# A change to a kernel

A Trainium2 kernel in raw Bass. Each change is traced through the code before it is run; then its result is given, and at the end why.

## The inputs

From the reference program:

~~~python
D_MODEL = 1024
BATCH = 1
SEQ = 128
DEPTH = 1
DEC_BATCH = 1
DEC_SEQ = 512
PAST_LEN = 128
GRID_W = 64
RMS_EPS = 1e-6
DN_HEADS = 8
DN_DK = 128
DN_DV = 128
DN_WK = DN_HEADS * DN_DK
DN_WV = DN_HEADS * DN_DV
DN_CONV = 3
DN_CHUNK = 64
NA_HEADS = 8
NA_HD = 64
NA_W = NA_HEADS * NA_HD
NA_KR = 8
NA_KC = 16
NA_QCB = 16
NA_SLAB = 32
NA_NCB = GRID_W // NA_QCB
FFN_HIDDEN = -(-8 * D_MODEL // (3 * 256)) * 256
OFF_Z = 2 * DN_WK + DN_WV
OFF_BETA = OFF_Z + DN_WV
OFF_A = OFF_BETA + 2 * DN_HEADS
OFF_NA = OFF_A + 2 * DN_HEADS
OFF_GATE = OFF_NA + 3 * NA_W
N_IN = OFF_GATE + 2 * D_MODEL
kernel_name = 'hybrid_deltanet_natten_dit_step'
_drawn_inputs = setup_inputs
def setup_inputs(seed: int = 0) -> dict:
    key = jax.random.key(seed)
    ks = jax.random.split(key, 26)
    f32 = jnp.float32
    D = D_MODEL
    def nrm(k, shape, s):
        return jax.random.normal(k, shape, f32) * s
    dt = jnp.exp(jax.random.uniform(ks[13], (DEPTH, 2, DN_HEADS), f32, math.log(1e-3), math.log(1e-1)))
    return {
        'x_prompt': nrm(ks[0], (BATCH, SEQ, D), 1.0),
        'x_sample': nrm(ks[1], (DEC_BATCH, DEC_SEQ, D), 1.0),
        'c': nrm(ks[2], (DEC_BATCH, D), 1.0),
        'cache_na_k': nrm(ks[3], (DEC_BATCH, DEPTH, PAST_LEN, NA_HEADS, NA_HD), 1.0),
        'cache_na_v': nrm(ks[4], (DEC_BATCH, DEPTH, PAST_LEN, NA_HEADS, NA_HD), 1.0),
        'state_dn': nrm(ks[5], (DEC_BATCH, DEPTH, 2, DN_HEADS, DN_DK, DN_DV), DN_DK ** -0.5),
        'c_ctx': nrm(ks[6], (D,), 1.0),
        'w_ada': nrm(ks[7], (DEPTH, D, 6 * D), 0.5 * D ** -0.5),
        'b_ada': nrm(ks[8], (DEPTH, 6 * D), 0.02),
        'norm1_g': 1.0 + nrm(ks[9], (DEPTH, D), 0.02),
        'w_in': nrm(ks[10], (DEPTH, D, N_IN), D ** -0.5),
        'dn_conv': nrm(ks[11], (DEPTH, DN_CONV, 2 * DN_WK + DN_WV), DN_CONV ** -0.5),
        'dn_a_log': jnp.log(jax.random.uniform(ks[12], (DEPTH, 2, DN_HEADS), f32, 1.0, 16.0)),
        'dn_dt_bias': dt + jnp.log(-jnp.expm1(-dt)),
        'dn_norm_g': 1.0 + nrm(ks[14], (DEPTH, DN_DV), 0.02),
        'w_pa': nrm(ks[15], (DEPTH, DN_WV, D), DN_WV ** -0.5),
        'na_qnorm_g': 1.0 + nrm(ks[16], (DEPTH, NA_HD), 0.02),
        'na_knorm_g': 1.0 + nrm(ks[17], (DEPTH, NA_HD), 0.02),
        'na_rpb': nrm(ks[18], (DEPTH, NA_HEADS, 2 * NA_KR - 1, 2 * NA_KC - 1), 0.1),
        'w_pb': nrm(ks[19], (DEPTH, NA_W, D), NA_W ** -0.5),
        'w_out': nrm(ks[20], (DEPTH, D, D), D ** -0.5),
        'norm2_g': 1.0 + nrm(ks[21], (DEPTH, D), 0.02),
        'ffn_w1': nrm(ks[22], (DEPTH, D, FFN_HIDDEN), D ** -0.5),
        'ffn_w3': nrm(ks[23], (DEPTH, D, FFN_HIDDEN), D ** -0.5),
        'ffn_w2': nrm(ks[24], (DEPTH, FFN_HIDDEN, D), FFN_HIDDEN ** -0.5),
    }
def setup_inputs(seed=0):
    import zlib
    import numpy as np
    out = dict(_drawn_inputs(seed))
    spreads = {}
    factors = {'cache_na_k': 5.32,
     'cache_na_v': 3.913,
     'state_dn': 6.653,
     'dn_norm_g': 26.873,
     'na_qnorm_g': 8.0,
     'na_knorm_g': 8.21,
     'na_rpb': 64.0,
     'norm2_g': 8.0}
    for name, (base, spread) in spreads.items():
        noise = np.random.default_rng([zlib.crc32(name.encode()), seed]).standard_normal(out[name].shape)
        drawn = base * np.exp(spread * noise) if base else spread * noise
        out[name] = jnp.asarray(drawn.astype(out[name].dtype))
    for name, factor in factors.items():
        out[name] = (out[name] * factor).astype(out[name].dtype)
    return out
~~~

## The kernel

This version passes the check below. Parts that the changes do not touch are left out, as marked.

~~~python
from contextlib import ExitStack
import numpy as np
import concourse.bass as bass
from concourse import mybir
F32 = mybir.dt.float32
F32R = mybir.dt.float32r
ACT = mybir.ActivationFunctionType
ALU = mybir.AluOpType
AX = mybir.AxisListType
ds = bass.ds
P = 128
D = 1024
KD = D // P
CTX, LAT = 128, 512
TOK = LAT + CTX
NT = TOK // P
CT = LAT // P
EPS = 1e-6
H, DK = 8, 128
U = 2 * NT
# ... lines 21 to 23 left out
NA_H, NA_D = 8, 64
# ... lines 25 to 29 left out
NU2 = KH + KD // 2
KP = NA_W // P
GRID_W, ROWS = 64, 8
# ... lines 33 to 39 stand in the diff
def shape_constants():
    k, i = np.arange(P)[:, None], np.arange(P)[None]
    squares = np.stack([k <= i, k >= i, k > i, k < i, k == i, k + i >= 0], 1).astype(np.float32)
# ... lines 43 to 58 left out
class Steps:
    def __init__(self, sem, names):
        self.sem, self.names, self.at = sem, names, {n: i + 1 for i, n in enumerate(names)}
        assert len(self.at) == len(names), names
        self.n, self.next = len(names), 0
    def done(self, ins, name):
        assert self.names[self.next % self.n] == name, (self.names[self.next % self.n], name)
        self.next += 1
        ins.then_inc(self.sem, 1)
    def value(self, turn, name):
        return (turn + 1) * self.n + self.at[name]
def wait_apart(e, passed, *waits):
    values = [value if isinstance(value, int) else e.to_reg(value) for _, value in waits]
    e.wait_ge(passed, 1)
# ... lines 73 to 79 stand in the diff
    for s in range(NT):
        if s:
            names += [f"ks {s} {d}" for d in "fb"]
        names += [f"y {s} {d}" for d in "fb"]
        names += [f"av {s} {d}" for d in "fb"]
    return names + ["ada rows", "ada", "turn o"]
# ... lines 86 to 125 left out
def dve_na_steps():
    names = ["q rows", "k rows", "T ctx"]
# ... lines 128 to 134 stand in the diff
        def sb(name, shape, stack=top, dtype=F32):
            return stack.enter_context(nc.sbuf_tensor(name, shape, dtype))
        def sem(name):
            return top.enter_context(nc.semaphore(name))
        sq_c = sb("sq_c", [P, 6, P])
# ... lines 140 to 150 left out
        ps = top.enter_context(nc.psum_tensor("ps", [P, 8, 512], F32))
# ... lines 152 to 164 left out
        ld_const = sem("ld_const")
# ... lines 166 to 187 left out
        ba_T = sem("ba_T")
        ba_turned = sem("ba_turned")
# ... lines 190 to 195 stand in the diff
        strip = {k: sem(f"strip_{k}") for k in "qkvz"}
        raw = {k: sem(f"raw_{k}") for k in "qkv"}
        conv_part = sem("conv_part")
        bk_part = sem("bk_part")
        ld_e = sem("ld_e")
# ... lines 201 to 206 stand in the diff
        slot = {"q": 0, "k": 1, "v": 2, "z": 3}
        pe_dn = Steps(sem("pe_dn"), pe_steps())
        act_dn = Steps(sem("act_dn"), act_steps())
        dve_dn = Steps(sem("dve_dn"), dve_steps())
        pool_dn = Steps(sem("pool_dn"), POOL_STEPS)
# ... lines 212 to 266 left out
        params = sb("params", [P, H, NPRM, U], work)
# ... lines 268 to 276 left out
        ba = sb("ba", [P, NT, 4 * H], start)
        alog = sb("alog", [P, 2 * H], start)
# ... lines 279 to 284 stand in the diff
        kq = sb("kq", [P, NT, 2, P], dn)
        zs = sb("zs", [P, TOK], dn)
        sqkq = sb("sqkq", [P, NT, 2, P], dn)
        krow = sb("krow", [P, NT, P], dn)
        vrow = sb("vrow", [P, NT, P], dn)
        kd = sb("kd", [P, U, P], dn)
        gm = sb("gm", [P, U, P], dn)
# ... lines 292 to 303 stand in the diff
        nrm = sb("nrm", [P, 2, NT], dn)
        rn = sb("rn", [P, 2, NT], dn)
        bk = sb("bk", [P, 2, U], dn)
        dtm = dt
        kqs = sqkq
        AT = gm
        LNTd = sb("LNTd", [P, U, P], dn)
        LNTp = sb("LNTp", [P, U, P], dn)
        Xc = sb("Xc", [P, U, 32], dn)
# ... lines 313 to 324 stand in the diff
        dn.close()
        na = work.enter_context(ExitStack())
# ... lines 327 to 388 left out
        def typed(t, lo=0, n=NT):
            return t.rearrange("p (d t) c -> p d t c", d=2)[:, :, lo:lo + n, :]
        @block.sync
        def _(e):
            e.dma_start(sq_c[:, :, :], A["squares"].rearrange("p (a b) -> p a b", a=6)).then_inc(ld_const, 16)
            e.dma_start(lv_c[:, :, :], A["levels"].rearrange("p (a b) -> p a b", b=32)).then_inc(ld_const, 16)
# ... lines 395 to 407 left out
            e.dma_start(alog[:, :], A["dn_a_log"].rearrange("o d h -> o (d h)").partition_broadcast(P)).then_inc(ld_ba, 16)
            e.dma_start(dtb[:, :], A["dn_dt_bias"].rearrange("o d h -> o (d h)").partition_broadcast(P)).then_inc(ld_ba, 16)
            e.dma_start(wba[:, :, :], w_in[:, :, OFF_BETA:OFF_BETA + 4 * H]).then_inc(ld_ba, 16)
            e.wait_ge(ada_mm, 1)
            for j in range(2):
                e.dma_start(WP[3][:, 4 * j:4 * j + 4, :], w_ada[:, 4 * j:4 * j + 4, 12 * P:16 * P]).then_inc(ld_wp[3][j], 16)
# ... lines 414 to 424 stand in the diff
                    for kind in "qkv":
                        off = "qkv".index(kind) * D
                        e.wait_ge(strip[kind], h + 1)
                        e.dma_start(W[:, slot[kind], :, :], w_in[:, :, ds(off + (h + 1) * P, P)]).then_inc(ld_w[kind], 16)
                e.wait_ge(pe_dn.sem, pe_dn.value(h - 1, "ada rows"))
                for j in range(2):
                    e.dma_start(WA[:, 4 * j:4 * j + 4, :], w_ada[:, 4 * j:4 * j + 4, ds((16 + h * 4) * P, 4 * P)]).then_inc(ld_wa[j], 16)
                def extra_in(j):
                    e.wait_ge(strip_e, h * NE + (j + 1))
                    e.dma_start(WE, w_in[:, :, ds(OFF_NA + (h * NE + j) * P, P)]).then_inc(ld_e, 16)
                def extra_store(j):
                    e.wait_ge(e_out, h * NE + (j + 2))
                    e.dma_start(ext_dram[ds(h * NE + j, 1), :, :].rearrange("o p c -> p (o c)"), stage).then_inc(st_e, 16)
# ... lines 438 to 445 left out
                if not more:
                    e.wait_ge(pe_dn.sem, pe_dn.value(H - 1, "ada rows"))
                    e.dma_start(fq, ext_dram[0:KP, :, :].rearrange("s p c -> p s c")).then_inc(ld_fq[0], 16)
                for d in range(2):
                    e.wait_ge(act_dn.sem, act_dn.value(h, f"state {'fb'[d]}"))
# ... lines 451 to 456 stand in the diff
            e.wait_ge(st_e, 16 * (NE * (H - 1) + NE_LAST) + 16)
            e.wait_ge(st_S, 16 * 2 * H + 32)
# ... lines 459 to 461 left out
            e.dma_start(rpb_dram[0:1, 32:32 + NA_H * RPB], A["na_rpb"][0].rearrange("h a b -> (h a b)").unsqueeze(0)).then_inc(rpb_pad, 16)
# ... lines 463 to 467 left out
            e.wait_ge(act_dn.sem, act_dn.value(H - 1, "ada"))
            e.wait_ge(pe_dn.sem, pe_dn.value(H - 1, "turn o"))
            e.wait_ge(pool_dn.sem, pool_dn.value(H - 1, "A"))
# ... lines 471 to 474 left out
            e.dma_start(ngain[:, 0, :], A["na_qnorm_g"].partition_broadcast(P).rearrange("p o d -> p (o d)")).then_inc(ld_nc, 16)
            e.dma_start(ngain[:, 1, :], A["na_knorm_g"].partition_broadcast(P).rearrange("p o d -> p (o d)")).then_inc(ld_nc, 16)
# ... lines 477 to 487 left out
            def pa_in(n, s):
                e.dma_start(W[:, s, :, :], pa_w[:, :, ds(n * P, P)]).then_inc(ld_pa[s], 16)
            def pb_in(n, s):
                e.dma_start(W[:, 2 + s, 0:KP, :], pb_w[:, :, ds(n * P, P)]).then_inc(ld_m[s], 16)
# ... lines 492 to 495 left out
            def pair(p, more):
                following = e.snap(p + 1) if more else None
                e.wait_ge(dve_na.sem, dve_na.value(p, "k rows"))
                e.dma_start(A["new_k"][0, 0].rearrange("t h d -> t (h d)")[:, ds(p * P, P)], krow_n[:, CT, :]).then_inc(st_k, 16)
# ... lines 500 to 535 left out
            def up_in(q, f, s):
                if q or not isinstance(f, int):
                    e.wait_ge(w_lo[s], unit(q, "up", f) + 1)
                e.dma_start(raw2[:, s, 0:KD, :], f1[s][:, :, ds(f * P + q * KH * P, P)]).then_inc(ld_u[s], 16)
            def down_in(q, g, s):
                e.wait_ge(w_lo[s], unit(q, "down", g) + 1)
                e.dma_start(raw2[:, s, :, :], f2[:, q * KH:(q + 1) * KH, ds(g * (2 * P) + s * P, P)]).then_inc(ld_u[s], 16)
# ... lines 543 to 573 left out
        def _(e):
            e.wait_ge(ld_const, 32)
            e.wait_ge(ld_vec, 16 * 7)
            e.transpose(ps[:, 0, 0:81], rows[0:81, 0, :], sq_c[0:81, ID, 0:81])
            e.transpose(ps[:, 0, 128:200], rows[0:72, 1, :], sq_c[0:72, ID, 0:72]).then_inc(vec_turned, 1)
# ... lines 579 to 629 left out
            for kind, before in (("k", "q"), ("v", "k")):
                e.wait_ge(raw[before], 1)
                for k in range(KD):
                    strip_mm(kind, k, 1)
                    if kind == "k" and k == 2:
                        e.wait_ge(ba_T, 1)
                        for t in range(NT):
# ... lines 637 to 647 stand in the diff
                def wait(steps, name, turn=h):
                    e.wait_ge(steps.sem, steps.value(turn, name))
                fill = [(kind, k) for kind in (("k", 1, "v") if more else (2, 3, 4, 5)) for k in range(KD)]
# ... lines 651 to 658 left out
                def filler(queue, n=1):
                    for _ in range(min(n, len(queue))):
                        kind, k = queue.pop(0)
                        if k == 0:
                            before = {"k": 1, "v": 2} if more else {2: 2, 3: 3, 4: 4, 5: 5, "z": 6}
# ... lines 664 to 666 left out
                                e.wait_ge(raw[{1: "k", "z": "v"}[kind]], h + 2)
                        if isinstance(kind, int):
# ... lines 669 to 681 stand in the diff
                    if more:
# ... lines 683 to 688 stand in the diff
                        m = e.matmul(ps[:, 7, 256 + w * NT + t:257 + w * NT + t], sqkq[:, t, w, :], sq_c[:, ONE, 0:1], start=True, stop=True, skip_group_check=True)
                pe_dn.done(m, "norm")
# ... lines 691 to 697 stand in the diff
                        at = 1 + t * P + (t == CT)
                        src = kq[:, t, 0, :] if w == 0 else conv[:, 2, at:at + P]
                        dst = ps[:, 2 + w, t * P:(t + 1) * P] if t < CT else ps[:, 4, w * P:(w + 1) * P]
                        m = e.transpose(dst, src, IDN)
                pe_dn.done(m, "turn k v")
                if more:
# ... lines 704 to 708 left out
                wait(act_dn, "L diag")
                wait(dve_dn, "L diag")
# ... lines 711 to 713 left out
                for n in range(1, 6):
                    filler(fill, 2 if more else (3, 2, 3)[(2 * n - 2) % 3])
                    wait(dve_dn, f"X{n - 1}")
                    if n == 5:
                        wait(act_dn, "L pairs")
# ... lines 719 to 722 left out
                    wait(dve_dn, f"XT{n - 1}")
# ... lines 724 to 727 left out
                    for u in range(U):
                        m = e.matmul(ps[:, 6, u * 32:(u + 1) * 32], XTd[:, u, :], Pc[:, u, :], start=True, stop=True, skip_group_check=True)
                    pe_dn.done(m, f"Y{n}")
                filler(fill, 2)
                wait_apart(e, vec_out, (act_dn.sem, act_dn.value(h, "Y5")), (dve_dn.sem, dve_dn.value(h, "Y5")))
# ... lines 733 to 746 stand in the diff
                wait(pool_dn, "kd")
                wait(pool_dn, "A")
# ... lines 749 to 783 left out
                wait_apart(e, vec_out, (act_dn.sem, act_dn.value(h, "ada rows")), (dve_dn.sem, dve_dn.value(h, f"o {NT - 1} b")))
# ... lines 785 to 788 left out
                for t in range(NT):
                    dst = ps[:, 2, t * P:(t + 1) * P] if t < CT else ps[:, 3, 0:P]
# ... lines 791 to 795 left out
            e.wait_ge(act_dn.sem, act_dn.value(H - 1, "ada"))
# ... lines 797 to 808 left out
            e.sem_inc(pe_na.sem, pe_na.n)
            def pair(p):
                def wait(steps, name, turn=p):
                    e.wait_ge(steps.sem, steps.value(turn, name))
# ... lines 813 to 932 left out
            for s in range(2):
                e.sem_inc(y_turned[s], 1)
# ... lines 935 to 952 left out
        def _(e):
            e.wait_ge(vec_turned, 1)
            e.wait_ge(zero_done, 1)
            e.activation(csT[:, :, 0:2], ps[:, 0, 65:81].rearrange("p (a k) -> p k a", a=2), ACT.Silu).then_inc(cond_silu, 1)
            e.activation(cols[:, 0:65], ps[:, 0, 0:65], ACT.Copy)
            e.activation(cols[:, CONV:CONV + 72], ps[:, 0, 128:200], ACT.Copy).then_inc(vec_out, 1)
            for t in range(NT):
                for j in range(2):
                    n = 2 * t + j
                    e.wait_ge(x_turned, n + 1)
                    e.activation(xT[:, 4 * j:4 * j + 4, t * P:(t + 1) * P], ps[:, 1 + n % 4, :].rearrange("p (k c) -> p k c", k=4), ACT.Copy).then_inc(x_out, 1)
# ... lines 964 to 969 left out
            e.wait_ge(zero_done, 1)
# ... lines 971 to 973 left out
            for i in range(4):
                e.wait_ge(ada_mm, i + 1)
                e.activation(arow0[:, i * 4 * P:(i + 1) * 4 * P], ps[:, 3 + i % 2, :], ACT.Copy).then_inc(ada_row, 1)
            def raw_out(kind, h1):
# ... lines 978 to 980 left out
                e.activation(raws[:, j, 2 + LAT:2 + TOK], ps[:, 1, 0:CTX], ACT.Copy).then_inc(raw[kind], 1)
            e.wait_ge(ld_ba, 48)
            e.activation(alog[:, :], alog[:, :], ACT.Exp).then_inc(ba_act, 1)
# ... lines 984 to 987 left out
            e.wait_ge(zero_done, 2)
            raw_out("q", 1)
            e.wait_ge(ba_dve, 1)
            e.activation(sp[:, 1, :, :], sp[:, 0, :, :], ACT.Abs).then_inc(ba_act, 1)
            e.wait_ge(ba_act, 2)
            e.activation(sp[:, 2, :, :], sp[:, 1, :, :], ACT.Exp, scale=-1.0).then_inc(ba_act, 1)
            e.wait_ge(ba_act, 3)
            e.activation(sp[:, 1, :, :], sp[:, 2, :, :], ACT.Ln, bias=1.0).then_inc(ba_act, 1)
            bet = ba[:, :, 0:2 * H].rearrange("p t (d h) -> p t d h", d=2)
            e.wait_ge(ba_dve, 1)
            pu = params[:, :, :, :].rearrange("p h k (d t) -> p h k d t", d=2)
            for d in range(2):
                e.activation(pu[:, :, BETA, d, :].rearrange("p h t -> p t h"), bet[:, :, d, :], ACT.Sigmoid)
            raw_out("k", 1)
            e.wait_ge(cum_mm, 1)
            for n in range(6):
                kind, d = (EG, EG, EK, EK, GL, GL)[n], n % 2
# ... lines 1005 to 1010 stand in the diff
                blocks = ps[:, 0, :].rearrange("p (r b c) -> p b r c", r=ROWS, c=KC)
                e.activation(stage[:, 0:LAT].rearrange("p (b r c) -> p b r c", b=CT, c=KC), blocks, ACT.Copy)
                e.activation(stage[:, LAT:TOK], ps[:, 1, 0:CTX], ACT.Copy).then_inc(e_out, 1)
            raw_out("v", 1)
            e.sem_inc(st_e, 16)
            e.sem_inc(e_out, 1)
            e.sem_inc(act_dn.sem, act_dn.n)
# ... lines 1018 to 1030 stand in the diff
                    wait(dve_dn, f"conv {kind}")
                    lat, ctx = conv[:, j, 1:1 + LAT], conv[:, j, 2 + LAT:2 + TOK]
                    to_lat, to_ctx = (lat, ctx) if kind == "v" else (kq[:, 0:CT, 1 - j, :], kq[:, CT, 1 - j, :])
# ... lines 1034 to 1044 left out
                wait(pe_dn, "norm")
                wait(pe_dn, "kq")
# ... lines 1047 to 1049 left out
                wait(pool_dn, "A", h - 1)
# ... lines 1051 to 1055 left out
                wait(pool_dn, "kd", h - 1)
                act_dn.done(e.activation(krow[:, 0:CT, :], ps[:, 2, :].rearrange("p (t c) -> p t c", t=CT), ACT.Copy), "k rows")
                wait(dve_dn, "L")
# ... lines 1059 to 1073 left out
                wait(pe_dn, "Y5")
                act_dn.done(e.activation(Yc[:, :, :], ps[:, 6, 0:U * 32].rearrange("p (u c) -> p u c", u=U), ACT.Copy), "Y5")
                wait(pe_dn, "P6")
# ... lines 1077 to 1083 left out
                for s in range(NT):
# ... lines 1085 to 1093 left out
                    for d in range(2):
                        u = d * NT + tile[d]
                        wait(pe_dn, f"y {s} {'fb'[d]}")
                        if s:
                            wait(pe_dn, f"av {s - 1} {'fb'[d]}")
                        act_dn.done(e.activation(vn[:, d, :], ps[:, (4, 6)[d], 0:P], ACT.Copy, scale=bk[:, 0, u:u + 1]), f"v {s} {'fb'[d]}")
                    if not s:
                        e.wait_ge(st_S, (h * 2 + 2) * 16)
                        for d in range(2):
                            wait(pe_dn, f"av 0 {'fb'[d]}")
# ... lines 1104 to 1109 left out
                wait(pe_dn, "ada rows")
                wait(pe_dn, "ada", h - 1)
# ... lines 1112 to 1118 left out
                wait(pe_dn, "ada")
# ... lines 1120 to 1127 left out
            e.wait_ge(pool_dn.sem, pool_dn.value(H - 1, "A"))
            for j in range(3):
                for t in range(NT):
                    n = j * NT + t
                    e.wait_ge(proj_mm, n + 1)
                    e.activation(qkv[:, j, t, :], ps[:, n % 4, :], ACT.Copy).then_inc(proj_out, 1)
# ... lines 1134 to 1146 left out
                def wait(steps, name, turn=p):
                    e.wait_ge(steps.sem, steps.value(turn, name))
# ... lines 1149 to 1182 left out
            e.sem_inc(act_mg.sem, 2)
# ... lines 1184 to 1200 left out
            def w_big(q, kind, turn, s):
# ... lines 1202 to 1204 left out
                e.activation(w_part[0][:, s, 0:k, :], raw2[:, s, 0:k, :], ACT.Copy).then_inc(w_hi[s], 1)
            w_big(0, "up", 0, 0)
            w_big(0, "up", 0, 1)
            for k in range(KD):
# ... lines 1209 to 1213 left out
                e.activation(h_part[0][:, k, :], h2[:, k % 2, :], ACT.Copy).then_inc(h_hi, 1)
# ... lines 1215 to 1220 left out
            def hid_big(q, f):
                e.wait_ge(hid_done, f + (KH * q + 2))
                e.activation(a_part[0][:, ds(f, 1), :].rearrange("p o c -> p (o c)"), hid, ACT.Copy).then_inc(a_hi, 1)
            def y_out(g, s):
# ... lines 1225 to 1227 left out
                e.activation(yo[:, s, CT, :], ps[:, 2 * s + 1, 0:P], ACT.Copy).then_inc(y_done[s], 1)
            e.sem_inc(silu_done, 1)
            for s in range(2):
                e.sem_inc(y_done[s], 1)
                e.sem_inc(st_y[s], 32)
# ... lines 1233 to 1254 left out
        def _(e):
            e.memset(csT[:, :, :], 0.0)
            e.memset(epsc[:, 0:1], EPS)
            e.memset(epsc[:, 1:2], DK * EPS).then_inc(zero_done, 1)
            e.memset(raws[:, :, :], 0.0).then_inc(zero_done, 1)
            e.memset(LNTd[:, :, :], 0.0)
            e.memset(LNTp[:, :, :], 0.0)
            e.memset(XTd[:, :, :], 0.0)
# ... lines 1263 to 1268 stand in the diff
            e.wait_ge(ada_sel, 4)
            b = cols[:, B_ADA:B_ADA + 16].unsqueeze(2).to_broadcast([P, 16, 2])
            e.tensor_tensor(mods[:, 0:16, :], ps[:, 7, 0:32].rearrange("p (s c) -> p s c", s=16), b, ALU.add).then_inc(ada_out, 1)
            e.wait_ge(ada_out, 1)
            e.scalar_tensor_tensor(gain1[:, :, :], mods[:, 8:16, :], 1.0, cols[:, N1:N1 + 8].unsqueeze(2).to_broadcast([P, KD, 2]), ALU.add, ALU.mult).then_inc(gain_done, 1)
# ... lines 1274 to 1276 left out
            for k in range(KD):
                e.tensor_tensor(hT[:, k, :], xT[:, k, :], rstd[:, :], ALU.mult).then_inc(xn_done, 1)
# ... lines 1279 to 1285 left out
            e.tensor_tensor(sp[:, 0, :, :], ps[:, 7, 64:64 + NT * 32].rearrange("p (t c) -> p t c", t=NT)[:, :, 2 * H:4 * H], dtb[:, :].unsqueeze(1).to_broadcast([P, NT, 2 * H]), ALU.add).then_inc(ba_dve, 1)
            e.wait_ge(ba_dve, 1)
            e.tensor_scalar(sp[:, 3, :, :], sp[:, 0, :, :], 0.0, None, ALU.max).then_inc(ba_dve, 1)
            e.wait_ge(ba_dve, 2)
            e.wait_ge(ba_act, 4)
            e.tensor_tensor(sp[:, 2, :, :], sp[:, 3, :, :], sp[:, 1, :, :], ALU.add).then_inc(ba_dve, 1)
            e.wait_ge(ba_dve, 3)
            e.tensor_scalar(sp[:, 0, :, :], sp[:, 2, :, :], -1.0, None, ALU.mult).then_inc(ba_dve, 1)
            e.wait_ge(ba_dve, 4)
# ... lines 1295 to 1303 stand in the diff
            e.wait_ge(cum_mm, 1)
            e.wait_ge(zero_done, 3)
            e.sem_inc(dve_dn.sem, dve_dn.n)
            def head(h, more):
                def wait(steps, name, turn=h):
                    e.wait_ge(steps.sem, steps.value(turn, name))
                def done(m, name):
                    dve_dn.done(m, name)
                wait(act_dn, f"v {NT - 1} b", h - 1)
                wait(pool_dn, "kd", h - 1)
                done(e.tensor_copy(prm[:, :, :], params[:, ds(h, 1), :, :].rearrange("p o k u -> p (o k) u")), "prm")
# ... lines 1315 to 1318 left out
                for kind in "qkv":
# ... lines 1320 to 1325 left out
                    e.tensor_scalar(conv[:, j, 1:1 + w], raws[:, j, 1:1 + w], taps[:, 1, j:j + 1], None, ALU.mult).then_inc(conv_part, 1)
                    e.wait_ge(conv_part, h * 6 + 2 * j + 1)
                    e.scalar_tensor_tensor(conv[:, j, 1:1 + w], raws[:, j, 0:w], taps[:, 0, j:j + 1], conv[:, j, 1:1 + w], ALU.mult, ALU.add).then_inc(conv_part, 1)
                    e.wait_ge(conv_part, h * 6 + 2 * j + 2)
                    done(e.scalar_tensor_tensor(conv[:, j, 1:1 + w], raws[:, j, 2:2 + w], taps[:, 2, j:j + 1], conv[:, j, 1:1 + w], ALU.mult, ALU.add), f"conv {kind}")
                wait(act_dn, "norm")
                done(e.reciprocal(rn[:, :, :], nrm[:, :, :]), "1/norm")
                wait(dve_dn, "1/norm")
# ... lines 1334 to 1338 left out
                e.tensor_tensor(bko[:, 0, :, :], bko[:, 1, :, :], rk, ALU.mult).then_inc(bk_part, 1)
                e.wait_ge(bk_part, h + 1)
                done(e.tensor_scalar(bk[:, 1, :], bk[:, 0, :], -1.0, None, ALU.mult), "-beta")
                wait(pe_dn, "turn k v")
                vb = nrm[:, 0, 0:CT].unsqueeze(2).to_broadcast([P, CT, P])
                done(e.tensor_tensor(vrow[:, 0:CT, :], ps[:, 3, :].rearrange("p (t c) -> p t c", t=CT), vb, ALU.mult), "v rows")
# ... lines 1345 to 1351 stand in the diff
                done(m, "L")
                wait(dve_dn, "L")
                for q in (0, 1):
                    m = e.tensor_copy(LNTd[q * 32:q * 32 + 32, :, q * 32:q * 32 + 32], LNT[q * 32:q * 32 + 32, :, q * 32:q * 32 + 32])
                done(m, "L diag")
                pc4, xc4 = typed(Pc[:, :, :]), typed(Xc[:, :, :])
                for n in range(5):
                    wait(pe_dn, f"P{n}")
                    mask = lv_c[:, 2 * n:2 * n + 2, :].unsqueeze(2).to_broadcast([P, 2, NT, 32])
                    done(e.tensor_tensor(pc4, ps[:, 5, 0:U * 32].rearrange("p (d t c) -> p d t c", d=2, t=NT), mask, ALU.mult), f"P{n}")
                    if n:
                        wait(pe_dn, f"Y{n}")
                        done(e.tensor_tensor(Xc[:, :, :], Xc[:, :, :], ps[:, 6, 0:U * 32].rearrange("p (u c) -> p u c", u=U), ALU.add), f"X{n}")
                    else:
                        wait(dve_dn, "P0")
                        done(e.tensor_tensor(Xc[:, :, :], Pc[:, :, :], lv_c[:, 2 * len(LEVELS), :].unsqueeze(1).to_broadcast([P, U, 32]), ALU.add), "X0")
                    wait(dve_dn, f"X{n}")
                    for q in range(4):
                        m = e.transpose(XTd[q * 32:q * 32 + 32, :, q * 32:q * 32 + 32], Xc[q * 32:q * 32 + 32, :, :])
# ... lines 1371 to 1390 stand in the diff
                    tile = ((CT, CT), (0, 3), (1, 2), (2, 1), (3, 0))[s]
                    if s:
                        for d in range(2):
# ... lines 1394 to 1396 left out
                            done(e.scalar_tensor_tensor(rr[:, d, :], ps[:, 2 + d, 0:P], prm[:, NEG_EG, u:u + 1], vrow[:, tile[d], :], ALU.mult, ALU.add), f"r {s} {'fb'[d]}")
                    for d in range(2):
                        u = d * NT + tile[d]
                        if 0 < s < NT - 1:
                            wait(pe_dn, f"av {s} {'fb'[d]}")
# ... lines 1402 to 1406 left out
                    for d in range(2):
                        wait(pe_dn, f"av {s} {'fb'[d]}")
# ... lines 1409 to 1419 left out
                wait(act_dn, "o norm")
                done(e.reciprocal(orn[:, :], orm[:, :]), "1/o norm")
                wait(dve_dn, "1/o norm")
# ... lines 1423 to 1431 left out
            for j in range(2):
                for t in range(NT):
                    n = j * NT + t
                    e.wait_ge(nsq_done, n + 1)
                    e.tensor_reduce(nss[:, j, t, :], nsq[:, n % 2, :].rearrange("p (h d) -> p h d", d=NA_D), AX.X, ALU.add).then_inc(nss_done, 1)
# ... lines 1437 to 1444 left out
            e.tensor_scalar(ngain[:, 0, :], ngain[:, 0, :], float(NA_D) ** -0.5, None, ALU.mult).then_inc(ngain_done, 1)
            e.wait_ge(ngain_done, 1)
            e.wait_ge(nrow_done, 2)
            e.sem_inc(dve_na.sem, dve_na.n)
            e.sem_inc(st_k, 16)
            def pair(p):
                def wait(steps, name, turn=p):
                    e.wait_ge(steps.sem, steps.value(turn, name))
                wait(pe_na, "turn", p - 1)
                for j, rows_ in enumerate((qrow, krow_n)):
# ... lines 1455 to 1459 left out
                    dst = rows_[:, 0:NT, :].rearrange("p t (h d) -> p t h d", d=NA_D)
# ... lines 1461 to 1464 left out
                for i in range(NU + 1):
                    if i < NU:
# ... lines 1467 to 1469 left out
                        add = bm[:, hh, c if c < CT else 0, lo:hi]
# ... lines 1471 to 1483 left out
            e.tensor_tensor(mods[:, 16:48, :], mods[:, 16:48, :], cols[:, B_ADA + 16:B_ADA + 48].unsqueeze(2).to_broadcast([P, 32, 2]), ALU.add).then_inc(mods_done, 1)
            e.wait_ge(mods_done, 1)
            e.scalar_tensor_tensor(gain2[:, :, :], mods[:, 32:40, :], 1.0, cols[:, N2:N2 + 8].unsqueeze(2).to_broadcast([P, KD, 2]), ALU.add, ALU.mult).then_inc(mods_done, 1)
            e.wait_ge(mods_done, 2)
            e.wait_ge(act_na.sem, act_na.value(KP - 1, "out"))
            e.sem_inc(dve_mg.sem, dve_mg.n)
# ... lines 1490 to 1508 left out
            def w_small(q, kind, turn, s):
                e.wait_ge(w_hi[s], unit(q, kind, turn) + 1)
                k = KD if kind == "up" else KH
                e.tensor_tensor(w_part[1][:, s, 0:k, :], raw2[:, s, 0:k, :], w_part[0][:, s, 0:k, :], ALU.subtract).then_inc(w_lo[s], 1)
            for s in range(2):
                e.sem_inc(w_lo[s], 1)
# ... lines 1515 to 1519 left out
            for k in range(KD + 1):
                if k < KD:
                    if k >= 2:
                        e.wait_ge(h_lo, k - 1)
                    e.tensor_tensor(h2[:, k % 2, :], xT[:, k, :], rstd2[:, :], ALU.mult).then_inc(xn2_done, 1)
                if k:
                    e.wait_ge(h_hi, k)
                    e.tensor_tensor(h_part[1][:, k - 1, :], h2[:, (k - 1) % 2, :], h_part[0][:, k - 1, :], ALU.subtract).then_inc(h_lo, 1)
            def hidden(q, f):
# ... lines 1529 to 1536 left out
                e.tensor_tensor(small, hid, big, ALU.subtract).then_inc(a_lo, 1)
# ... lines 1538 to 1546 left out
            e.sem_inc(hid_done, 1)
            e.sem_inc(a_lo, 1)
            for s in range(2):
                e.sem_inc(x_done[s], 1)
# ... lines 1551 to 1567 left out
                    result(q, g, 0)
            result(1, KD // 2 - 1, 1)
# ... lines 1570 to 1597 stand in the diff
            e.wait_ge(dve_dn.sem, dve_dn.value(H - 1, "o out"))
            e.wait_ge(act_dn.sem, act_dn.value(H - 1, "ada"))
# ... lines 1600 to 1604 left out
            e.sem_inc(pool_na.sem, 2)
            def pair(p):
                for hh in range(2):
                    e.wait_ge(ld_bias[hh], p * (16 * ROWS) + 16 * ROWS)
                    e.wait_ge(dve_na.sem, dve_na.value(p - 1, f"max {NU // 2 * (hh + 1) - 1}"))
                    for c in range(CT):
# ... lines 1611 to 1615 left out
                        for j in range(n):
                            dst = bm[:, hh, c, at + j * P:at + (j + 1) * P].rearrange("p (r x) -> p r x", r=ROWS)
# ... lines 1618 to 1632 left out
    A = {n: nc.dram_tensor("in_" + n, a.shape, mybir.dt.from_np(a.dtype), kind="ExternalInput").ap() for n, a in arrays.items()}
    for name, shape in _OUTS:
        A[name] = nc.dram_tensor("out_" + name, shape, F32, kind="ExternalOutput").ap()
# ... lines 1636 to 1638 left out
~~~

## The check

Each version is built for the chip and then run in the instruction-level simulator with its race detector on. The run must end, and the outputs must be finite and agree with the reference within bounds. A version can fail by a data race, a semaphore race, a deadlock, NaN or inf, wrong values, a read of memory that it has not written, or a refusal by the build. The simulator fills memory that was never written with NaN and refuses most reads of bytes that still belong to an earlier tile. The race detector takes semaphore waits and drains, with what follows from them, as order. Queue order serves between TensorE's matmuls and transposes, except in the row-tile case below; on another engine it does not order a compute instruction's write after an earlier compute instruction's read, whatever the distance. It also counts as data races, when nothing orders them, two engines on one PSUM bank and 32-partition quadrant, reads included; two matmuls from different row tiles of one tiling mode into one bank and quadrant; and two Pool instructions in which different Q7 cores both read or both write the same 16 partitions, the cores being counted from each operand's start partition. A wait on an engine's compute instruction covers its earlier compute instructions. Most reads of SBUF or PSUM bytes last written under another tensor's name are refused, padding included.

## Change 1, to the kernel above

~~~diff
--- before.py
+++ after.py
@@ -33,7 +33,7 @@
 KR, KC = 8, 16
 RPB = (2 * KR - 1) * (2 * KC - 1)
 NEG = -1e30
-G, EG, NEG_EG, EK, GL, BETA = range(6)
+NG, EG, NEG_EG, EK, GL, BETA = range(6)
 NPRM = 6
 LEVELS = (1, 2, 4, 8, 16)
 LE, GE, GT, LT, ID, ONE = range(6)
@@ -73,7 +73,7 @@
     for (sem, _), value in zip(waits, values):
         e.wait_ge(sem, value)
 def pe_steps():
-    names = ["dt", "norm", "kq", "turn k v", "P0"]
+    names = ["norm", "kq", "turn k v", "P0"]
     for n in (1, 2, 3, 4, 5):
         names += [f"P{n}", f"Y{n}"]
     names += ["P6", "Y6"]
@@ -128,7 +128,7 @@
     for i in range(NU + 1):
         names += ([f"max {i}", f"-max {i}"] if i < NU else []) + ([f"1/sum {i - 1}", f"P {i - 1}"] if i else [])
     return names
-POOL_STEPS = ["g mask", "decay", "kd", "A"]
+POOL_STEPS = ["kd", "A", "dt"]
 def build(nc, A):
     top = ExitStack()
     with top:
@@ -190,6 +190,11 @@
         ba_act = sem("ba_act")
         ba_dve = sem("ba_dve")
         cum_mm = sem("cum_mm")
+        gc_mm = sem("gc_mm")
+        gc_out = sem("gc_out")
+        st_gc = sem("st_gc")
+        ld_gc = sem("ld_gc")
+        dt_sub = sem("dt_sub")
         prm_done = sem("prm_done")
         zero_done = sem("zero_done")
         ld_w = {k: sem(f"ld_w_{k}") for k in "qkvz"}
@@ -201,6 +206,7 @@
         strip_e = sem("strip_e")
         e_out = sem("e_out")
         st_e = sem("st_e")
+        gc_dram = nc.dram_tensor("gc_dram", (2 * H, TOK), F32)
         ext_dram = nc.dram_tensor("ext_dram", (NE * (H - 1) + NE_LAST, P, TOK), F32)
         ld_S = sem("ld_S")
         st_S = sem("st_S")
@@ -279,6 +285,7 @@
         dtb = sb("dtb", [P, 2 * H], start)
         sp = sb("sp", [P, 4, NT, 2 * H], start)
         baT = sb("baT", [4 * H, TOK], start)
+        gcr = sb("gcr", [40, TOK], start)
         arow0 = sb("arow0", [P, 16 * P], start)
         start.close()
         dn = work.enter_context(ExitStack())
@@ -292,12 +299,14 @@
         dt = sb("dt", [P, U, P], dn)
         LNT = sb("LNT", [P, U, P], dn)
         Sc = sb("Sc", [P, 2, P], dn)
-        rr = sb("rr", [P, 2, P], dn)
-        vn = sb("vn", [P, 2, P], dn)
+        rv = sb("rv", [P, 4, P], dn)
+        rr, vn = rv[:, 0:2, :], rv[:, 2:4, :]
+        arow = rv[:, :, :].rearrange("p a c -> p (a c)")
         tq = sb("tq", [P, 2, P], dn)
         ob = sb("ob", [P, 2, NT, P], dn)
         prm = sb("prm", [P, NPRM, U], dn)
-        arow = sb("arow", [P, 4 * P], dn)
+        GCB = sb("GCB", [P, 2, TOK], dn)
+        msk = sb("msk", [P, 2, P], dn)
         taps = sb("taps", [P, 3, 3], dn)
         raws = sb("raws", [P, 3, TOK + 4], dn)
         conv = sb("conv", [P, 3, TOK + 4], dn)
@@ -313,12 +322,11 @@
         Pc = sb("Pc", [P, U, 32], dn)
         Yc = sb("Yc", [P, U, 32], dn)
         XTd = sb("XTd", [P, U, P], dn)
-        X64 = sb("X64", [P, U, 64], dn)
-        P6c = sb("P6c", [P, U, 64], dn)
+        X64 = sb("X64", [P, NT, 64], dn)
+        P6c = sb("P6c", [P, NT, 64], dn)
         XT = sb("XT", [P, U, P], dn)
         S = sb("S", [P, 2, P], dn)
-        osum = sb("osum", [P, NT, P], dn)
-        osq, osc = ob[:, 0, :, :], ob[:, 1, :, :]
+        osum, osq, osc = ob[:, 0, :, :], ob[:, 0, :, :], ob[:, 1, :, :]
         oss = sb("oss", [P, NT], dn)
         orm = sb("orm", [P, NT], dn)
         orn = sb("orn", [P, NT], dn)
@@ -414,11 +422,16 @@
             for kind in "qkv":
                 off = "qkv".index(kind) * D
                 e.dma_start(W[:, slot[kind], :, :], w_in[:, :, off:off + P]).then_inc(ld_w[kind], 16)
+            def decay_rows(h):
+                e.dma_start(GCB[:, :, :], gc_dram.rearrange("(d h) c -> h d c", d=2)[ds(h, 1), :, :].rearrange("o d c -> (o d) c").partition_broadcast(P)).then_inc(ld_gc, 16)
             def head(h, more):
                 for d in range(2):
                     e.wait_ge(pe_dn.sem, pe_dn.value(h - 1, f"ks {NT - 1} b"))
                     e.wait_ge(dve_dn.sem, dve_dn.value(h - 1, f"S {NT - 2} b"))
                     e.dma_start(S[:, d, :], A["state_dn"][0, 0, d, ds(h, 1), :, :].rearrange("o k v -> k (o v)")).then_inc(ld_S, 16)
+                if more:
+                    e.wait_ge(pool_dn.sem, pool_dn.value(h - 1, "dt"))
+                    decay_rows(h + 1)
                 e.wait_ge(strip["z"], h + 1)
                 e.dma_start(W[:, slot["z"], :, :], w_in[:, :, ds(OFF_Z + h * P, P)]).then_inc(ld_w["z"], 16)
                 if more:
@@ -451,6 +464,11 @@
                     e.dma_start(A["new_state"][0, 0, d, ds(h, 1), :, :].rearrange("o k v -> k (o v)"), Sc[:, d, :]).then_inc(st_S, 16)
                 extra_store(n - 1)
             e.wait_ge(ada_sel, 4)
+            e.wait_ge(gc_out, 1)
+            for d in range(2):
+                e.dma_start(gc_dram[d * H:(d + 1) * H, :], gcr[32 * d:32 * d + H, :]).then_inc(st_gc, 16)
+            e.wait_ge(st_gc, 32)
+            decay_rows(0)
             with e.Fori(0, H - 1) as h:
                 head(h, True)
             head(H - 1, False)
@@ -637,11 +655,16 @@
                             m = e.transpose(ps[:, 7, 64 + t * 32:96 + t * 32], baT[:, t * P:(t + 1) * P], sq_c[0:4 * H, ID, 0:4 * H])
                         m.then_inc(ba_turned, 1)
                     if kind == "v" and k == 3:
-                        e.wait_ge(ba_dve, 6)
+                        e.wait_ge(ba_dve, 5)
                         gl = sp[:, 3, :, :]
                         for n, (mat, d) in enumerate(((LE, 0), (GE, 1), (GT, 0), (LT, 1), (ONE, 0), (ONE, 1))):
                             m = e.matmul(ps[:, 2, n * 40:(n + 1) * 40], sq_c[:, mat, :], gl[:, :, d * H:(d + 1) * H], start=True, stop=True, skip_group_check=True)
                         m.then_inc(cum_mm, 1)
+                        for d in range(2):
+                            for t in range(NT):
+                                dst = ps[32 * d:32 * d + H, 3 + t // CT, (t % CT) * P:(t % CT + 1) * P]
+                                m = e.matmul(dst, sp[:, 3, t, d * H:(d + 1) * H], sq_c[:, LE + d, :], start=True, stop=True, skip_group_check=True)
+                        m.then_inc(gc_mm, 1)
             e.sem_inc(strip_e, 1)
             e.sem_inc(pe_dn.sem, pe_dn.n)
             def head(h, more):
@@ -669,13 +692,6 @@
                             extra_mm(kind, k)
                         else:
                             strip_mm(kind, k, h + 1 if kind == "z" else h + 2)
-                wait(pool_dn, "g mask")
-                wait(dve_dn, "o out", h - 1)
-                wait(act_dn, "ada", h - 1)
-                for d in range(2):
-                    e.matmul(ps[:, 2 + d, :], sq_c[:, (GT, LT)[d], :], gm[:, d * NT:d * NT + CT, :], start=True, stop=True)
-                    m = e.matmul(ps[:, 4, d * P:(d + 1) * P], sq_c[:, (GT, LT)[d], :], gm[:, d * NT + CT, :], start=True, stop=True, skip_group_check=True)
-                pe_dn.done(m, "dt")
                 e.wait_ge(e_out, h * NE + 1)
                 e.wait_ge(raw["v"], h + 1)
                 for k in range(KD):
@@ -683,6 +699,8 @@
                         strip_mm("q", k, h + 2)
                     else:
                         extra_mm(0, k)
+                wait(dve_dn, "o out", h - 1)
+                wait(act_dn, "ada", h - 1)
                 wait(act_dn, "square")
                 for w in range(2):
                     for t in range(NT):
@@ -691,7 +709,6 @@
                 for t in range(NT):
                     m = e.matmul(ps[:, 5 + t // 2, (t % 2) * 256:(t % 2) * 256 + 256], kq[:, t, 0, :], kq[:, t, :, :], start=True, stop=True, skip_group_check=True)
                 pe_dn.done(m, "kq")
-                wait(act_dn, "decay")
                 wait(act_dn, "silu v")
                 for w in range(2):
                     for t in range(NT):
@@ -733,14 +750,14 @@
                 for u in range(U):
                     lo, hi, d = (0, 64, 0) if u < NT else (64, 0, 1)
                     c = (u % NT) * 64
-                    m = e.matmul(ps[hi:hi + 64, 5 + d, c:c + 64], LNT[lo:lo + 64, u, hi:hi + 64], X64[lo:lo + 64, u, :], start=True, stop=True, skip_group_check=True)
+                    m = e.matmul(ps[hi:hi + 64, 5 + d, c:c + 64], LNT[lo:lo + 64, u, hi:hi + 64], X64[lo:lo + 64, u % NT, :], start=True, stop=True, skip_group_check=True)
                 pe_dn.done(m, "P6")
                 filler(fill, 2 if more else 3)
                 wait_apart(e, vec_out, (act_dn.sem, act_dn.value(h, "P6")), (dve_dn.sem, dve_dn.value(h, "P6")))
                 for u in range(U):
                     lo, hi, d = (0, 64, 0) if u < NT else (64, 0, 1)
                     c = (u % NT) * 64
-                    m = e.matmul(ps[lo:lo + 64, 2 + d, c:c + 64], P6c[hi:hi + 64, u, :], XT[hi:hi + 64, u, hi:hi + 64], start=True, stop=True, skip_group_check=True)
+                    m = e.matmul(ps[lo:lo + 64, 2 + d, c:c + 64], P6c[hi:hi + 64, u % NT, :], XT[hi:hi + 64, u, hi:hi + 64], start=True, stop=True, skip_group_check=True)
                 pe_dn.done(m, "Y6")
                 wait(act_dn, "Y6")
                 wait(dve_dn, "Y6")
@@ -1005,6 +1022,11 @@
                 src = ps[:, 2, n * 40:(n + 1) * 40].rearrange("p (t h) -> p t h", h=H)
                 m = e.activation(pu[:, :, kind, d, :].rearrange("p h t -> p t h"), src, ACT.Exp)
             m.then_inc(prm_done, 1)
+            e.wait_ge(gc_mm, 1)
+            for d in range(2):
+                e.activation(gcr[32 * d:32 * d + H, 0:LAT], ps[32 * d:32 * d + H, 3, :], ACT.Copy)
+                m = e.activation(gcr[32 * d:32 * d + H, LAT:TOK], ps[32 * d:32 * d + H, 4, 0:CTX], ACT.Copy)
+            m.then_inc(gc_out, 1)
             def extra_out(j, h):
                 e.wait_ge(strip_e, h * NE + (j + 2))
                 e.wait_ge(st_e, h * (16 * NE) + 16 * (j + 1))
@@ -1018,13 +1040,8 @@
             def head(h, more):
                 def wait(steps, name, turn=h):
                     e.wait_ge(steps.sem, steps.value(turn, name))
-                wait(pe_dn, "dt")
-                wait(dve_dn, "L", h - 1)
-                wait(pool_dn, "A", h - 1)
-                for d in range(2):
-                    e.activation(dt[:, d * NT:d * NT + CT, :], ps[:, 2 + d, :].rearrange("p (t c) -> p t c", t=CT), ACT.Exp)
-                    m = e.activation(dt[:, d * NT + CT, :], ps[:, 4, d * P:(d + 1) * P], ACT.Exp)
-                act_dn.done(m, "decay")
+                wait(pool_dn, "dt", h - 1)
+                act_dn.done(e.activation(dt[:, :, :], dt[:, :, :], ACT.Exp), "decay")
                 wait(pe_dn, "turn o", h - 1)
                 for kind in "qkv":
                     j = "qkv".index(kind)
@@ -1263,6 +1280,8 @@
             e.memset(XT[:, :, :], 0.0)
             e.memset(X64[:, :, :], 0.0)
             e.memset(conv[:, :, :], 0.0).then_inc(zero_done, 1)
+            e.wait_ge(ld_const, 32)
+            e.tensor_scalar(msk[:, :, :], sq_c[:, LE:GE + 1, :], 1.0, -NEG, ALU.subtract, ALU.mult).then_inc(zero_done, 1)
             e.wait_ge(rms_done, 1)
             e.reciprocal(rstd[:, :], rms[:, :]).then_inc(rstd_done, 1)
             e.wait_ge(vec_out, 1)
@@ -1295,9 +1314,9 @@
             e.tensor_tensor(sp[:, 3, :, :], sp[:, 0, :, :], alog[:, :].unsqueeze(1).to_broadcast([P, NT, 2 * H]), ALU.mult).then_inc(ba_dve, 1)
             e.wait_ge(ba_dve, 5)
             pu = params[:, :, :, :].rearrange("p h k (d t) -> p h k d t", d=2)
+            e.wait_ge(cum_mm, 1)
             for d in range(2):
-                m = e.tensor_copy(pu[:, :, G, d, :].rearrange("p h t -> p t h"), sp[:, 3, :, d * H:(d + 1) * H])
-            m.then_inc(ba_dve, 1)
+                e.tensor_scalar(pu[:, :, NG, d, :].rearrange("p h t -> p t h"), ps[:, 2, d * 40:(d + 1) * 40].rearrange("p (t h) -> p t h", h=H), -1.0, None, ALU.mult)
             e.wait_ge(prm_done, 1)
             e.tensor_scalar(params[:, :, NEG_EG, :], params[:, :, EG, :], -1.0, None, ALU.mult).then_inc(prm_done, 1)
             e.wait_ge(prm_done, 2)
@@ -1345,7 +1364,7 @@
                 e.tensor_scalar(vrow[:, CT, :], ps[:, 4, P:2 * P], nrm[:, 0, CT:CT + 1], None, ALU.mult)
                 done(e.tensor_copy(krow[:, CT, :], ps[:, 4, 0:P]), "kv ctx")
                 wait(act_dn, "kq")
-                wait(pool_dn, "decay")
+                wait(act_dn, "decay")
                 wait(dve_dn, "-beta")
                 for u in range(U):
                     m = e.scalar_tensor_tensor(LNT[:, u, :], kqs[:, u % NT, 0, :], bk[:, 1, u:u + 1], dtm[:, u, :], ALU.mult, ALU.mult)
@@ -1371,20 +1390,20 @@
                     done(m, f"XT{n}")
                 e.tensor_copy(X64[0:32, 0:NT, 0:32], Xc[0:32, 0:NT, :])
                 e.tensor_copy(X64[32:64, 0:NT, 32:64], Xc[32:64, 0:NT, :])
-                e.tensor_copy(X64[64:96, NT:U, 0:32], Xc[64:96, NT:U, :])
-                done(e.tensor_copy(X64[96:128, NT:U, 32:64], Xc[96:128, NT:U, :]), "X64")
+                e.tensor_copy(X64[64:96, 0:NT, 0:32], Xc[64:96, NT:U, :])
+                done(e.tensor_copy(X64[96:128, 0:NT, 32:64], Xc[96:128, NT:U, :]), "X64")
                 for q in range(4):
                     m = e.transpose(XT[q * 32:q * 32 + 32, :, q * 32:q * 32 + 32], Xc[q * 32:q * 32 + 32, :, :])
                 done(m, "XT diag")
                 wait(act_dn, "Y5")
                 e.tensor_copy(X64[32:64, 0:NT, 0:32], Yc[32:64, 0:NT, :])
-                done(e.tensor_copy(X64[64:96, NT:U, 32:64], Yc[64:96, NT:U, :]), "Y5")
+                done(e.tensor_copy(X64[64:96, 0:NT, 32:64], Yc[64:96, NT:U, :]), "Y5")
                 e.transpose(XT[0:32, 0:NT, 32:64], Yc[32:64, 0:NT, :])
                 e.transpose(XT[64:96, 0:NT, 96:128], Yc[96:128, 0:NT, :])
                 e.transpose(XT[32:64, NT:U, 0:32], Yc[0:32, NT:U, :])
                 done(e.transpose(XT[96:128, NT:U, 64:96], Yc[64:96, NT:U, :]), "XT64")
                 wait(pe_dn, "P6")
-                done(e.tensor_copy(P6c[0:64, NT:U, :], ps[0:64, 6, 0:NT * 64].rearrange("p (u c) -> p u c", u=NT)), "P6")
+                done(e.tensor_copy(P6c[0:64, 0:NT, :], ps[0:64, 6, 0:NT * 64].rearrange("p (u c) -> p u c", u=NT)), "P6")
                 wait(pe_dn, "Y6")
                 done(e.tensor_copy(XT[64:128, NT:U, 0:64], ps[64:128, 3, 0:NT * 64].rearrange("p (u c) -> p u c", u=NT)), "Y6")
                 for s in range(NT):
@@ -1570,28 +1589,35 @@
         @block.gpsimd
         def _(e):
             e.wait_ge(prm_done, 2)
-            e.wait_ge(zero_done, 3)
+            e.wait_ge(zero_done, 4)
             e.sem_inc(strip["z"], 1)
             e.sem_inc(st_S, 32)
-            e.sem_inc(pool_dn.sem, pool_dn.n)
+            e.sem_inc(pool_dn.sem, pool_dn.n - 1)
+            def decays(h):
+                e.wait_ge(ld_gc, h * 16 + 16)
+                own = params[:, ds(h, 1), NG, :].rearrange("p o (d t) -> p (o d) t", d=2).unsqueeze(3).to_broadcast([P, 2, NT, P])
+                e.tensor_tensor(typed(dt[:, :, :]), GCB[:, :, :].rearrange("p d (t c) -> p d t c", t=NT), own, ALU.add).then_inc(dt_sub, 1)
+                e.wait_ge(dt_sub, h + 1)
+                upto = msk[:, :, :].unsqueeze(2).to_broadcast([P, 2, NT, P])
+                pool_dn.done(e.tensor_tensor(typed(dt[:, :, :]), typed(dt[:, :, :]), upto, ALU.add), "dt")
             def head(h, more):
                 def wait(steps, name, turn=h):
                     e.wait_ge(steps.sem, steps.value(turn, name))
-                def per_unit(kind):
-                    return prm[:, kind, :].rearrange("p (d t) -> p d t", d=2).unsqueeze(3).to_broadcast([P, 2, NT, P])
                 wait(dve_dn, "prm")
-                wait(pe_dn, f"av {NT - 1} b", h - 1)
-                tri = sq_c[:, LE:GE + 1, :].unsqueeze(2).to_broadcast([P, 2, NT, P])
-                pool_dn.done(e.tensor_tensor(typed(gm[:, :, :]), tri, per_unit(G), ALU.mult), "g mask")
-                wait(act_dn, "decay")
-                pool_dn.done(e.tensor_tensor(typed(dtm[:, :, :]), typed(dt[:, :, :]), tri, ALU.mult), "decay")
                 wait(act_dn, "k rows")
                 wait(dve_dn, "kv ctx")
                 wait(pe_dn, "turn o", h - 1)
-                pool_dn.done(e.tensor_tensor(typed(kd[:, :, :]), krow[:, :, :].unsqueeze(1).to_broadcast([P, 2, NT, P]), per_unit(EK), ALU.mult), "kd")
+                per_unit = prm[:, EK, :].rearrange("p (d t) -> p d t", d=2).unsqueeze(3).to_broadcast([P, 2, NT, P])
+                pool_dn.done(e.tensor_tensor(typed(kd[:, :, :]), krow[:, :, :].unsqueeze(1).to_broadcast([P, 2, NT, P]), per_unit, ALU.mult), "kd")
                 wait(act_dn, "kq")
-                wait(pool_dn, "decay")
+                wait(act_dn, "decay")
                 pool_dn.done(e.tensor_tensor(typed(AT[:, :, :]), kqs[:, :, 1, :].unsqueeze(1).to_broadcast([P, 2, NT, P]), typed(dtm[:, :, :]), ALU.mult), "A")
+                if more:
+                    wait(pool_dn, "A")
+                    wait(dve_dn, "L")
+                    decays(h + 1)
+            pool_dn.next = pool_dn.n - 1
+            decays(0)
             with e.Fori(0, H - 1) as h:
                 head(h, True)
             head(H - 1, False)
~~~

### Trace

1. Diff inventory, in order.
   - Constants: `G` becomes `NG`. `pe_steps` loses "dt". `POOL_STEPS` becomes kd, A, dt.
   - New semaphores `gc_mm`, `gc_out`, `st_gc`, `ld_gc`, `dt_sub`. New DRAM `gc_dram` [16, 640].
   - SBUF: `gcr` in `start`. `rr`, `vn`, `arow` become views of `rv`. New `GCB` and `msk`. `X64` and `P6c` are halved. `osum` aliases `ob[:, 0]`.
   - Sync: `decay_rows`, the `gcr` store, and a `GCB` reload per head.
   - PE preamble: `ba_dve` wait 6 becomes 5, plus ten matmuls into banks 3 and 4. PE head: the "dt" matmuls go and two waits move.
   - ACT: preamble copies to `gcr`; `decay` becomes an in-place Exp on `dt`.
   - DVE: `msk` build, and `NG` from PSUM bank 2. `X64`/`P6c` indices change. `LNT` waits on ACT `decay`.
   - Pool: `decays`; "g mask" and "decay" removed.

2. Step counters. `POOL_STEPS` has n = 3, and Pool adds `pool_dn.n - 1` = 2. `pool_dn.next = pool_dn.n - 1` then lets `decays(0)` record "dt", which brings the semaphore to 3. ACT at h = 0 waits `value(-1, "dt")` = 0·3 + 3 = 3, so it is met. The loop body records kd, A, dt (4, 5, 6 for h = 0), and ACT at h = 1 waits 6. The last head records kd and A with next at 0 mod 3, so the assertions hold. `dt_sub` is waited at h + 1 and is raised once per `decays`. The counts agree.

3. Arithmetic. The old product summed g over k > p and k ≤ c, masked by `tri`. The new form is gc[c] − gc[p] + `msk`. `msk` = (sq − 1)·1e30, which is 0 or −1e30, and Exp makes the latter 0. For d = 0 both `NG` and the row matmul use LE; for d = 1 both use GE (`LE + d`). Row h of `gcr[32 * d:32 * d + H]` is stored at `gc_dram[d * H ...]`, and `"(d h) c -> h d c"` reads it back as [d, c] for one head. The values match.

4. `GCB` and `dt` lifetimes. For head 0 sync waits `gc_out` 1, stores twice, waits `st_gc` 32 and then loads, so the DRAM read is ordered. In head h it waits pool "dt" of h − 1 before loading h + 1, so Pool has finished with `GCB`. `decays(h+1)` overwrites `dt` after pool "A" and DVE "L" of h; these are the two readers of `dt`, and both follow ACT `decay`. Between the two Pool instructions of `decays` stands `e.wait_ge(dt_sub, h + 1)`. All of these are ordered.

5. Removed waits on `AT` (= `gm`). Pool formerly waited PE "av" of h − 1. It still waits `turn o` of h − 1 before "kd", and that PE step comes later in the same head, so "A" cannot overtake PE's reads.

6. `rv` aliases. `arow` is filled after PE "ada rows", which follows the "av" steps. ACT waits PE "ada" before it ends the head, so its next `vn` write is ordered. DVE's `rr` write has its waits in left-out lines; the printed lines do not decide that one, although PE's later `ks` steps come after "ada" in queue order.

7. Space. `GCB` adds 5120 bytes and `msk` adds 1024. The separate `arow` saves 2048, `osum` 2560, and `X64` with `P6c` 2560. The net for `dn` is −1024 bytes. `gcr` adds 2560 to the earlier `start` stack. No refusal is visible from this.

8. Operand rules. `gcr` activations start at partitions 0 and 32. The matmul outputs have 8 partitions at 0 and 32, with K = 128 and N = 128, each inside one bank. Pool's operands (`GCB`, `params`, `msk`, `dt`) are all SBUF. `GCB` is loaded whole before use, and `gcr`'s unwritten rows 8–31 are never stored. These operands are legal.

9. Banks 3 and 4 in the preamble. ACT read them earlier for `arow0`. PE reaches the "v" strip only through hT, which descends from `gain1`, `ada_out` and `ada_sel`, whose matmuls consume `arow0`; the exact PE wait is left out. The new reader on ACT is followed by "silu v" of head 0, which PE awaits before "turn k v" writes bank 3 again. No conflict is seen there.

10. Bank 2 in the preamble. The cumulative matmuls write `ps[:, 2, n * 40:(n + 1) * 40]` and raise `cum_mm` to 1. ACT runs `e.wait_ge(cum_mm, 1)` and then six Exp activations with `src = ps[:, 2, n * 40:(n + 1) * 40]`, the last raising `prm_done` to 1. DVE now also runs `e.wait_ge(cum_mm, 1)` and then, for d = 0 and 1, `e.tensor_scalar(pu[:, :, NG, ...], ps[:, 2, d * 40:(d + 1) * 40]...)`. Both engines therefore read bank 2 on all 128 partitions. Is there an order between them?

11. Order test. DVE's `e.wait_ge(prm_done, 1)` stands after the two `tensor_scalar` reads, so those reads do not follow ACT's. In the other direction, ACT between its `cum_mm` wait and its activations has only the tuple line and `src`, with no wait on DVE. Before that it waited `ba_dve` 1, which precedes the new reads. DVE raises no semaphore on the `NG` instructions at all; the first one after them is `prm_done` 2, which itself needs ACT's 1. So neither set is ordered before the other, and both start from the same semaphore value.

12. Does read against read matter? The Trainium skill's PSUM page says two engines on one bank and quadrant at once raise a collision, ScalarE read with VectorE read included, even at disjoint columns. The check counts the same pair as a data race. In the old code DVE's copy came from `sp` in SBUF, so bank 2 had a single reader here. The suspicion holds.

13. Remaining places. `zero_done` is raised four times in DVE order (csT/epsc, `raws`, `conv`, `msk`), so Pool's wait for 4 is met. `X64` and `P6c` with `u % NT` use the lower partitions for d = 0 and the upper for d = 1 (swapped for `P6c`), so the halves stay disjoint.

14. Weighing. The counters, decay arithmetic, `dt` and `GCB` handoffs and space close. The one certain fault is in the preamble, before any head: ACT's Exp reads and DVE's `NG` reads of PSUM bank 2, both released by `cum_mm` 1 and unordered on every schedule. The forecast is a data race reported as a PSUM bank conflict.

Verdict before the run: it fails with a data race (chance of passing: 4 in 100).

### Result

The version failed with a data race.

~~~text
PsumBankConflict: PSUM bank conflict (core 0): Activation READ(ps) and the earlier DVE READ(ps) both use PSUM bank 2, partitions 0-31, and nothing orders them: the earlier instruction is DVE instruction #46 and engine Activation is only synchronized with DVE instructions through #44.
Prior Instruction I-4665 : DVE TensorScalarPtr out=[dt.float32@params_set+5:[[480, 128], [1, 5], [60, 8]]] in=[dt.float32@ps_set+1064:[[4096, 128], [1, 40]], -1] op0=AluOpType.mult reverse0=False op1=AluOpType.bypass reverse1=False apply_transpose=False is_tensor_scalar_addr=False is_scalar_tensor_tensor=False is_tensor_tensor_scan=False negate_second_output=False 
Current Instruction I-3564 : ACT Activation wait:S[cum_mm]>=1 out=[dt.float32@params_set+10:[[480, 128], [1, 5], [60, 8]]] in=[dt.float32@ps_set+1024:[[4096, 128], [1, 40]], 0, 1, 0] func=ActivationFunctionType.Exp 
~~~

## Trying a fix

Step 11 already holds the fault. The earlier instruction, DVE #46, is an `NG` `tensor_scalar` on bank 2; Activation's Exp waits only `cum_mm` and knows DVE through #44. A repair can order the two readers. Moving `prm_done` 1 above the loop does so without a new semaphore.

~~~diff
--- before.py
+++ after.py
@@ -1316,7 +1316,7 @@
             pu = params[:, :, :, :].rearrange("p h k (d t) -> p h k d t", d=2)
             e.wait_ge(cum_mm, 1)
+            e.wait_ge(prm_done, 1)
             for d in range(2):
                 e.tensor_scalar(pu[:, :, NG, d, :].rearrange("p h t -> p t h"), ps[:, 2, d * 40:(d + 1) * 40].rearrange("p (t h) -> p t h", h=H), -1.0, None, ALU.mult)
-            e.wait_ge(prm_done, 1)
             e.tensor_scalar(params[:, :, NEG_EG, :], params[:, :, EG, :], -1.0, None, ALU.mult).then_inc(prm_done, 1)
             e.wait_ge(prm_done, 2)
~~~

`prm_done` 1 sits on the last of ACT's six Exp reads, so both DVE reads of bank 2 follow them. ACT needs no later DVE step to raise it, so no deadlock arises, and every count and byte stays. Pool's `prm_done` 2 still covers the `NG` writes. What remains is a hidden second fault: `osum` and `osq` now share `ob[:, 0]`, and DVE's `prm` may overlay `start` tensors still being read; left-out lines decide both. Chance of passing: 77 in 100.

The patched version passed the check.

The pass confirms that ordering DVE's `NG` reads of bank 2 after ACT's Exp reads removes the conflict, and that the simulator meets no second fault, `osum` with `osq` and `prm` included; the patched version was not run on a chip. The patch cures the fault. It gives up only the freedom of the `NG` reads to go before or between the Exps. Equally, ACT could wait before its first Exp on an increment raised by the last `NG` read; that was not run. The `cum_mm` wait kept before the loop is now redundant there.

## Why change 1 failed

The check counts accesses of two engines to one PSUM bank and quadrant as a data race where nothing orders them, reads included, and the skill's PSUM page states the same rule. Before the change DVE copied `G` from `sp` in SBUF, so it made no such read here.

The fault would also matter on a chip if the reads overlapped: the page reports a `PSUM_COLLISION` error for a ScalarE read against a VectorE read, and that colliding readers mostly get wrong data (not run here).

The trace in hindsight. The forecast was right. Steps 10 to 12 decided it, and the result names that bank and that pair. Steps 6 and 9 rested partly on left-out lines, the `rr` waits and PE's wait on hT; the patched version, which keeps those lines, passed the simulator, so the checker objects to neither.

To carry over. When an operand moves from SBUF to a PSUM bank that another engine also reads or writes, look for an order between the two engines' accesses in a shared 32-partition quadrant, two reads included; a common wait on the producing matmul does not give one, and on trn2 a VectorE read and a ScalarE read collide there if they overlap in time.
